# A change to a kernel

A Trainium2 kernel in raw Bass. Each change is traced through the code before it is run; then its result is given, and at the end why.

## The inputs

From the reference program:

~~~python
D_MODEL = 1024
BATCH = 1
SEQ = 512
DEPTH = 1
HEAD_DIM = 64
H_NSA = 4
H_DIL = 6
H_SB = 6
DIL_PAIRS = ((128, 1), (512, 4), (2048, 16))
N_DIL_GROUPS = len(DIL_PAIRS)
H_PER_DIL = H_DIL // N_DIL_GROUPS
CMP_LEN = 32
CMP_STRIDE = 16
CMP_HIDDEN = 128
SEL_BLOCK = 64
SEL_TOPK = 16
WIN_NSA = 512
Q_BLOCK = 128
D_FF = 4 * D_MODEL
N_SOFTMAX_HEADS = H_NSA + H_DIL
RMS_EPS = 1e-6
NEG_INF = -1e30
FORCE_BONUS = 1e4
NSA_Q_W = H_NSA * HEAD_DIM
NSA_KV_W = 6 * HEAD_DIM
NSA_GATE_W = 3 * H_NSA
DIL_W = 3 * H_DIL * HEAD_DIM
SB_W = 3 * H_SB * HEAD_DIM
D_PROJ = NSA_Q_W + NSA_KV_W + NSA_GATE_W + DIL_W + SB_W
PROJ_SPLITS = (NSA_Q_W, NSA_Q_W + NSA_KV_W, NSA_Q_W + NSA_KV_W + NSA_GATE_W,
               NSA_Q_W + NSA_KV_W + NSA_GATE_W + DIL_W)
D_CAT = (H_NSA + H_PER_DIL + H_SB) * HEAD_DIM
DEPTH_2 = 2
CHUNK = 64
N_MIXERS = 2
RWKV_HEAD = 64
RWKV_HEADS = D_MODEL // RWKV_HEAD
DECAY_LORA = 64
AAA_LORA = 64
MV_LORA = 32
GATE_LORA = 160
GN_EPS = 64e-5
CONV_WIDTH = 31
def setup_inputs(seed=0):
    out = dict(first_inputs(seed))
    for name, value in second_inputs(seed + 1).items():
        if name != "x":
            out[name + "_2"] = value
    return out
def setup_inputs(seed=0):
    import zlib
    import numpy as np
    out = dict(_drawn_inputs(seed))
    spreads = {}
    factors = {'norm_mix': 3.493,
     'qk_gain_nsa': 8.0,
     'qk_gain_dil': 8.0,
     'cmp_pe': 2.995,
     'mem_norm_g_2': 8.0,
     'norm_xattn_g_2': 8.0,
     'rwkv_w1_2': 3.434,
     'rwkv_w2_2': 3.43,
     'rwkv_ln_g_2': 3.316,
     'rwkv_ln_b_2': 8.0,
     'conv_b_in_2': 7.59,
     'conv_dw_b_2': 4.285,
     'conv_ln_g_2': 2.875,
     'conv_ln_b_2': 8.0,
     'conv_b_out_2': 5.16}
    for name, (base, spread) in spreads.items():
        noise = np.random.default_rng([zlib.crc32(name.encode()), seed]).standard_normal(out[name].shape)
        drawn = base * np.exp(spread * noise) if base else spread * noise
        out[name] = jnp.asarray(drawn.astype(out[name].dtype))
    for name, factor in factors.items():
        out[name] = (out[name] * factor).astype(out[name].dtype)
    return out
~~~

## The kernel

This version passes the check below. Parts that the changes do not touch are left out, as marked.

~~~python
from contextlib import ExitStack
import numpy as np
import concourse.bass as bass
from concourse import mybir
F32 = mybir.dt.float32
F32R = mybir.dt.float32r
ACT = mybir.ActivationFunctionType
ALU = mybir.AluOpType
AX = mybir.AxisListType
P = 128
T = 512
D = 1024
KD = D // P
HD = 64
NB = T // P
MEM = 256
RING = 4
AHEAD = 2
N_CMP = 31
# ... lines 20 to 22 left out
T_Q, T_CMP, T_KSEL, T_KWIN, T_V, T_DQ, T_DK, T_DV, T_SQ, T_SK, T_SV = 0, 2, 3, 4, 5, 6, 9, 12, 15, 18, 21
N_PROJ = 24
V_TILES = [T_V, T_DV, T_DV + 1, T_DV + 2, T_SV, T_SV + 1, T_SV + 2]
# ... lines 26 to 31 left out
VEC_SIZES = [("norm_mix", 8), ("norm_mlp", 8), ("mem_norm", 8), ("mix0", 8), ("mix1", 8),
             ("xattn0", 8), ("xattn1", 8), ("ffn0", 8), ("ffn1", 8), ("final", 8), ("mu", 48),
             ("w0", 8), ("a0", 8), ("k_k", 8), ("k_a", 8), ("r_k", 8), ("ln_g", 8), ("ln_b", 8),
             ("cb_in", 16), ("cdw", 8 * TAPS), ("cdw_b", 8), ("cln_g", 8), ("cln_b", 8), ("cb_out", 8),
             ("fdw0", 44 * 3), ("fdw1", 44 * 3), ("gains", 6)]
VEC = {}
_at = 0
for _n, _s in VEC_SIZES:
# ... lines 40 to 47 stand in the diff
    CST[_n] = _at
    _at += _s
N_CONST = _at
N_KEEP = CST["dist"]
class Signal:
    def __init__(self, nc, name):
        self.sem = nc.alloc_semaphore(name)
        self.base = 0
    def __call__(self, n):
        return self.base + n
class Core:
    def __init__(self, nc):
        self.nc = nc
        self.signals = {}
        self.tiles = 0
        self.chunk = 0
        self.first = self.limit = 0
    def tile(self, name, shape, dtype):
        self.tiles += 1
        return self.nc.sbuf_tensor(f"{name}_{self.tiles}", shape, dtype)
    def sig(self, *names):
        for n in names:
            if n not in self.signals:
                self.signals[n] = Signal(self.nc, n)
        out = [self.signals[n] for n in names]
        return out if len(out) > 1 else out[0]
    def slots(self):
        return [self.sig(f"slot{j}_loaded") for j in range(RING)]
    def vec(self, name, i):
        c = VEC[name] + i
        return self.vecs[:, c:c + 1]
# ... lines 79 to 86 left out
def load_everything(k, a):
    loaded, made, free, used, sq, ac = k.sig("loaded", "made", "bank_free", "chunk_used", "squared", "squares_added")
    with k.tile("sq0", [P, KD, T], F32) as sqt, k.nc.Block() as block:
        @block.sync
        def _(sp):
            sp.dma_start(k.x[:, :, :], a["x"]).then_inc(loaded.sem, 16)
        @block.scalar
        def _(act):
            act.dma_start(k.vecs[:, :], a["vecs"]).then_inc(loaded.sem, 16)
            act.dma_start(k.consts[:, :], a["consts"][:, 0:N_KEEP]).then_inc(loaded.sem, 16)
            act.wait_ge(loaded.sem, loaded(48))
            for m in range(KD):
                act.activation(sqt[:, m, :], k.x[:, m, :], ACT.Square).then_inc(sq.sem, 1)
# ... lines 100 to 119 left out
    k.bias = {1e-6: k.eps[:, 0:1], 64e-6: k.eps[:, 1:2], 64e-5: k.eps[:, 2:3], 1e-5: k.eps[:, 3:4], 1.0: k.eps[:, 4:5]}
# ... lines 121 to 124 left out
def open_ring(k, stack, n_chunks):
    k.raw = stack.enter_context(k.tile("raw", [P, RING, 1024], F32))
# ... lines 127 to 132 left out
        def _(sp):
            for n in range(RING + AHEAD):
                if n >= RING:
                    sp.wait_ge(lo_r.sem, lo_r(n - RING + 1))
                sp.dma_start(k.raw[:, n % RING, :], k.wall[k.first + n]).then_inc(slots[n % RING].sem, 16)
        @block.scalar
        def _(act):
            for n in range(AHEAD):
                act.wait_ge(slots[n].sem, slots[n](16))
                act.activation(k.w.hi[:, n, :], k.raw[:, n, :], ACT.Copy).then_inc(hi_r.sem, 1)
        @block.gpsimd
        def _(g):
            for n in range(AHEAD):
                g.wait_ge(hi_r.sem, hi_r(n + 1))
                g.tensor_tensor(k.w.lo[:, n, :], k.raw[:, n, :], as_float(k.w.hi[:, n, :]), ALU.subtract
                                ).then_inc(lo_r.sem, 1)
# ... lines 149 to 161 left out
def linear(k, m_tiles, kt, src, act=None, vector=None, pool=None, width=T, feed=None, unroll=False):
# ... lines 163 to 178 left out
    with nc.Block() as block:
        @block.sync
        def _(sp):
            ahead = AHEAD + RING
            def load(i, j):
                sp.wait_ge(lo_r.sem, lo_r(i * RING + (j + 1 + AHEAD)))
                s = (j + ahead) % RING
                at = k.chunk + j + ahead
# ... lines 187 to 265 left out
        def _(e):
            if feed is not None:
                feed.vector(e)
            if vector is not None:
                for i in (range(n_groups) if unroll else passes(e, n_groups, False, False)):
                    for j in range(4):
                        vector(e, i, j)
# ... lines 273 to 283 left out
def copy_out(k, out, scale=1.0, width=T):
# ... lines 285 to 289 left out
def residual(k, kt, src, per=1, bias=None, squares=True):
    used, free, added, sq, ac = k.sig("chunk_used", "bank_free", "added", "squared", "squares_added")
    with k.tile("sqr", [P, 2, T], F32) as sqt:
# ... lines 293 to 317 left out
        linear(k, KD, kt, src, vector=vector, act=act if squares_ else None, pool=pool if squares_ else None, unroll=True)
# ... lines 319 to 322 left out
class Norm:
# ... lines 324 to 327 left out
        pe.matmul(k.ps[:, 4, :], k.ones[:, :], k.squares[:, :], start=True, stop=True).then_inc(k.sig("summed").sem, 1)
    def scalar(self, act):
        k = self.k
        summed, root, whole_r, hi = k.sig("summed", "root", "normed", "fed_hi")
# ... lines 332 to 336 left out
    def vector(self, v):
        k = self.k
        root, inverse, whole_r, hi, fed = k.sig("root", "inverse", "normed", "fed_hi", "fed")
# ... lines 340 to 376 left out
class Mix:
# ... lines 378 to 381 left out
    def scalar(self, act):
        whole_r, hi = self.k.sig("normed", "fed_hi")
        for m in range(KD):
            act.wait_ge(whole_r.sem, whole_r(m + 1))
            act.activation(self.dst.hi[:, m, :], self.xm[:, m % 4, :], ACT.Copy).then_inc(hi.sem, 1)
    def vector(self, v):
# ... lines 388 to 393 left out
        for m in range(KD):
            if m >= 4:
                v.wait_ge(fed.sem, fed(m - 3))
            v.scalar_tensor_tensor(self.xm[:, m % 4, :], self.xx[:, m, :], k.vec("mu", 8 * self.i + m), self.h[:, m, :],
                                   ALU.mult, ALU.add).then_inc(whole_r.sem, 1)
# ... lines 399 to 406 left out
def gates_of(k, h, gates_w, gates, valid):
    wgl, gs, gt, gv = k.sig("gate_w_loaded", "gate_sums", "gates_made", "gates_masked")
    with k.nc.Block() as block:
        @block.tensor
        def _(pe):
            pe.wait_ge(wgl.sem, wgl(16))
            for b in range(NB):
                for m in range(KD):
                    mm = pe.matmul(k.ps[:, 4, b * 16:b * 16 + 12], h[:, m, b * P:(b + 1) * P], gates_w[:, m, :],
                                   start=(m == 0), stop=(m == KD - 1))
            mm.then_inc(gs.sem, 1)
        @block.scalar
        def _(act):
            act.wait_ge(gs.sem, gs(1))
            act.activation(gates[:, :, :], k.ps[:, 4, 0:64].rearrange("p (b g) -> p b g", b=NB)[:, :, 0:12],
                           ACT.Sigmoid).then_inc(gt.sem, 1)
        @block.vector
        def _(v):
            v.wait_ge(gt.sem, gt(1))
            v.tensor_scalar(gates[:, 0, 0:12:3], gates[:, 0, 0:12:3], valid, None, ALU.mult).then_inc(gv.sem, 1)
    wgl.base += 16
# ... lines 428 to 515 stand in the diff
            kv = pr[:, T_CMP, :].rearrange("p (n j) -> p j n", j=16)
            for half in range(2):
# ... lines 518 to 567 stand in the diff
    for h in range(4):
        for b, key in ((0, None), (1, T_KSEL), (2, T_KWIN)):
            units.append((T_Q + h // 2, h % 2, key, (0, 64 * (b == 2)), 0, SLOPES[6 + h]))
    for j in range(2):
        for g in range(3):
            units.append((T_DQ + g, j, T_DK + g, (1 + g, 64 * j), 1 + g, SLOPES[2 * g + j]))
    U = len(units)
    sc, bi, mx, ex, wt, scaled, scaled_v, tr, pt_r, pv, oe, sm, mg = k.sig(
        "scores", "biased", "maxima", "exps", "weights", "scaled_by_pool", "scaled_by_vector", "transposed", "transposed_out", "pv_done",
        "mixer_out", "small_steps", "merged_exps")
    with k.tile("sm_p", [P, U - 4, T - P], F32) as p_even, k.tile("sm_p2", [P, 2, T], F32) as p_odd, k.tile("sm_pc", [P, 2, 4, 32], F32) as p_cmp, \
          k.tile("sm_pt", [P, 3, T], F32) as pt, \
         k.tile("sm_st", [P, 2, 6, 32], F32) as st, nc.Block() as block:
        NM, L, W, E, NMM, EL = range(6)
# ... lines 582 to 593 left out
        def _(pe):
# ... lines 595 to 603 left out
            def turn(qb, u):
# ... lines 605 to 646 left out
        def _(v):
            def bias(qb, u):
# ... lines 649 to 758 left out
def stick_breaking(k, pr, vt, cat):
# ... lines 760 to 762 left out
    z_r, chain, ln_r, sp_raw, sp_r, l_r, at_raw, at_r, o_r, oe = k.sig(
        "z_ready", "softplus_steps", "softplus_log", "softplus_raw", "softplus_ready", "log_weights", "weights_raw",
        "weights_ready", "sb_out", "sb_out_taken")
    n = len(units)
    with k.tile("sb_sp", [P, 8, T], F32) as sp_t, k.tile("sb_at", [P, 8, T], F32) as at, \
# ... lines 768 to 863 left out
        def _(g):
            def strict(t):
                return g.affine_select(t, t, [[1, P]], ALU.is_ge, 0.0, base=-1, channel_multiplier=-1)
            for u in range(-4, n):
                if u + 4 < n:
                    g.wait_ge(sp_raw.sem, sp_raw(u + 5))
                    strict(sp_t[:, (u + 4) % 8, 0:P]).then_inc(sp_r.sem, 1)
# ... lines 871 to 873 left out
                strict(at[:, u % 8, 0:P]).then_inc(at_r.sem, 1)
# ... lines 875 to 879 left out
def first_block(k, a, stop):
    nc = k.nc
    with ExitStack() as outer:
        tile = lambda st, name, *shape: st.enter_context(k.tile(name, [P, *shape], F32))
        cat = tile(outer, "cat", 6, T)
        with ExitStack() as mixers:
            pr = tile(mixers, "proj", N_PROJ, T)
            far = tile(mixers, "dist", N_CONST - N_KEEP)
            gates = tile(mixers, "gates", NB, 12)
            kc = tile(mixers, "kc", 32)
            vc = tile(mixers, "vc", 64)
            dist = far[:, 0:2048].rearrange("p (a t) -> p a t", a=4)
            dist_cmp = far[:, 2048:2048 + 128].rearrange("p (a t) -> p a t", a=4)
            with ExitStack() as st:
                h = tile(st, "h", KD, T)
                gw = tile(st, "gates_w", KD, 12)
                with ExitStack() as st2:
                    hs = Split(st2, k, "h", KD, T)
                    far_loaded = k.sig("distances_loaded")
                    out = copy_out(k, pr)
                    def act(e, i, j):
                        if isinstance(i, int) and i == 0 and j == 0:
                            e.dma_start(far[:, :], a["consts"][:, N_KEEP:N_CONST]).then_inc(far_loaded.sem, 16)
                            e.dma_start(gw[:, :, :], a["w_gate"]).then_inc(k.sig("gate_w_loaded").sem, 16)
                        out(e, i, j)
                    linear(k, N_PROJ, KD, hs, act=act, feed=Norm(k, "norm_mix", hs, h))
                gates_of_valid = far[:, 2176:2177]
                with nc.Block() as block:
                    @block.vector
                    def _(v):
# ... lines 910 to 918 stand in the diff
        split_tiles(k, cat, cs, 6)
        residual(k, 6, cs)
    if stop == 1:
        return
    mlp(k)
def split_tiles(k, whole, dst, n):
    hi, lo = k.sig("fed_hi", "fed_lo")
    with k.nc.Block() as block:
        @block.scalar
        def _(act):
            for m in range(n):
                act.activation(dst.hi[:, m, :], whole[:, m, :], ACT.Copy).then_inc(hi.sem, 1)
        @block.vector
        def _(v):
            for m in range(n):
                v.wait_ge(hi.sem, hi(m + 1))
                v.tensor_tensor(dst.lo[:, m, :], whole[:, m, :], as_float(dst.hi[:, m, :]), ALU.subtract).then_inc(lo.sem, 1)
    hi.base += n
    lo.base += n
def mlp(k):
    used, free, relued, whole_r, hi, lo = k.sig("chunk_used", "bank_free", "relued", "hidden_whole", "hidden_hi", "hidden_lo")
    half = F1 // P // 2
    with ExitStack() as st:
        hs = Split(st, k, "h", KD, T)
        h = st.enter_context(k.tile("h", [P, KD, T], F32))
        hid = Split(st, k, "hidden", half, T)
        rl = st.enter_context(k.tile("relu", [P, 2, T], F32))
        sq = st.enter_context(k.tile("relu2", [P, 2, T], F32))
        def act(e, i, j):
# ... lines 948 to 951 left out
            e.activation(dyn(hid.hi, i * 4 + j), rl[:, j % 2, :], ACT.Square).then_inc(hi.sem, 1)
        def vector(e, i, j):
            e.wait_ge(relued.sem, relued(i * 4 + (j + 1)))
            e.tensor_tensor(sq[:, j % 2, :], rl[:, j % 2, :], k.ps[:, j, :], ALU.mult).then_inc(free.sem, 1)
# ... lines 956 to 964 left out
def time_mix_inputs(k, a, r, kk, vv, inner_w, inner_a, inner_g):
    nc = k.nc
    summed, root, inverse, normed, shifted, ld, mixed, sums, inner_r, xu = k.sig(
# ... lines 968 to 973 left out
            def _(pe):
                pe.matmul(k.ps[:, 4, :], k.ones[:, :], k.squares[:, :], start=True, stop=True).then_inc(summed.sem, 1)
            @block.scalar
            def _(act):
                act.wait_ge(summed.sem, summed(1))
                act.activation(k.root[:, :], k.ps[:, 4, :], ACT.Sqrt, scale=1.0 / D, bias=k.bias[1e-6]).then_inc(root.sem, 1)
# ... lines 980 to 1000 left out
            def _(sp):
                sp.dma_start(wa[:, :, :], a["lora_a"]).then_inc(ld.sem, 16)
# ... lines 1003 to 1036 left out
def low_rank_outputs(k, a, inner_w, inner_a, sg, aa):
    ld, s2, t2 = k.sig("lora_loaded", "lora_out", "lora_taken")
    with k.tile("lora_b", [P, 2, D], F32) as wb, k.nc.Block() as block:
        @block.sync
        def _(sp):
            sp.dma_start(wb[0:64, :, :], a["lora_b"][0:64, 0:2, :]).then_inc(ld.sem, 16)
# ... lines 1043 to 1053 left out
        def _(act):
            for n, (dst, bias) in enumerate(((sg, "w0"), (aa, "a0"))):
                for m in range(KD):
                    t = n * KD + m
                    act.wait_ge(s2.sem, s2(t + 1))
                    act.activation(dst[:, m, :], k.ps[:, 4 + t % 4, :], ACT.Sigmoid, bias=k.vec(bias, m)).then_inc(t2.sem, 1)
# ... lines 1060 to 1062 left out
class Pairs:
# ... lines 1064 to 1072 left out
        self.M, self.T, self.Tt, self.U, self.Mo = sb("M", 8, T), sb("T", 8, P), sb("Tt", 8, P), sb("U", 8, P), sb("Mo", 2, 8, P)
# ... lines 1074 to 1084 left out
        cut = lambda t: t.rearrange("p (c t) -> p c t", c=NB)
# ... lines 1086 to 1155 left out
        tv, tok, tokc, pr, prm, i1, t0, yc = k.sig("vec_vector", "by_token", "by_token_taken", "products", "masked",
                                                   "single_inverse", "single_turned", "y_taken")
# ... lines 1158 to 1189 left out
        pr, prm, i0, i1 = k.sig("products", "masked", "single_coupled", "single_inverse")
# ... lines 1191 to 1194 left out
        ident = k.ident.unsqueeze(1).to_broadcast([P, 4, P])
# ... lines 1196 to 1211 left out
            def _(v):
                for t in (self.S, self.Spc):
                    v.memset(t[:, :], 0.0).then_inc(self.k.sig("made").sem, 1)
                for step in range(5):
                    self.vectors_vector(v, 0, step)
                self.products_vector(v, 0)
            @block.scalar
            def _(act):
                for step in range(4):
                    self.vectors_scalar(act, 0, step)
                self.products_scalar(act, 0)
            @block.tensor
            def _(pe):
                for step in range(2):
                    self.vectors_tensor(pe, 0, step)
                self.products_tensor(pe, 0)
            @block.gpsimd
            def _(g):
                self.vectors_pool(g, 0)
# ... lines 1231 to 1233 left out
    def pair(self, p):
# ... lines 1235 to 1238 left out
        xr, xc, hr, hc, gs, gc = k.sig("ak_v", "ak_v_taken", "h_sums", "h_taken", "g_sums", "g_taken")
# ... lines 1240 to 1246 left out
        with k.nc.Block() as block:
# ... lines 1248 to 1335 left out
            def _(act):
# ... lines 1337 to 1358 left out
                for i in range(NB):
                    act.wait_ge(yr.sem, yr(i + 1))
                    act.activation(self.r[:, p, i * P:(i + 1) * P], k.ps[:, 6 + i % 2, 0:P], ACT.Copy).then_inc(yc.sem, 1)
# ... lines 1362 to 1364 left out
            def _(v):
                if more:
                    self.vectors_vector(v, p + 1, 0)
                for l in range(1, LV + 1):
                    for b in range(2):
                        if l < LV:
                            v.wait_ge(gr.sem, gr(2 * (l - 1) + b + 1))
                            v.tensor_tensor(units(Tm, b), units(Tm, b), self.bank(1 + 3 * b), ALU.add).then_inc(tu.sem, 1)
                        v.wait_ge(gtr.sem, gtr(2 * (l - 1) + b + 1))
                        v.tensor_tensor(units(Tt, b), units(Tt, b), self.bank(2 + 3 * b), ALU.add).then_inc(ttu.sem, 1)
# ... lines 1375 to 1377 left out
                v.wait_ge(hc.sem, hc(4))
                for i in range(NB):
# ... lines 1380 to 1383 left out
                    v.tensor_tensor(self.SA[:, i % 2, :], k.ps[:, 4, 0:P], self.H[:, i, :], ALU.add).then_inc(sat.sem, 1)
                    if i < NB - 1:
                        v.wait_ge(snr.sem, snr(i + 1))
                        v.wait_ge(ss.sem, ss(2 * i + 2))
                        for hh in range(2):
                            o = slice(64 * hh, 64 * hh + 64)
                            v.scalar_tensor_tensor(self.S[o, o], k.ps[o, 5, o], sm[o, 16 + i:17 + i], self.Spc[o, o],
                                                   ALU.mult, ALU.add).then_inc(st.sem, 1)
                if more:
                    self.products_vector(v, p + 1)
        for s, c in ((mo, 12), (ur, 12), (uc, 12), (gr, 10), (gtr, 12), (tu, 10), (ttu, 12), (xr, 2), (xc, 4), (hr, 2),
                     (hc, 4), (gs, 1), (gc, 4), (sar, 4), (sat, 4), (snr, 3), (st, 8), (ss, 8), (yr, 4), (yc, 4)):
            s.base += c
        if more:
# ... lines 1398 to 1449 stand in the diff
                act.wait_ge(ce.sem, ce(m + 1))
# ... lines 1451 to 1463 stand in the diff
    with ExitStack() as outer:
        tile = lambda st, name, *shape: st.enter_context(k.tile(name, [P, *shape], F32))
        r, kk, vv = (tile(outer, n, KD, T) for n in ("r", "kk", "vv"))
        inner_g, inner_w, inner_a = tile(outer, "inner_g", 2, T), tile(outer, "inner_w", T), tile(outer, "inner_a", T)
        with ExitStack() as first:
            open_ring(k, first, 3 * KD)
# ... lines 1470 to 1486 left out
def norm_memory(k, mem):
    squared, summed, root, inverse, normed = k.sig("squared", "summed", "root", "inverse", "normed")
    with k.tile("sqm", [P, KD, MEM], F32) as sq, k.nc.Block() as block:
        @block.scalar
        def _(act):
            for m in range(KD):
                act.activation(sq[:, m, :], mem[:, m, :], ACT.Square).then_inc(squared.sem, 1)
            act.wait_ge(summed.sem, summed(1))
            act.activation(k.root[:, 0:MEM], k.ps[:, 4, 0:MEM], ACT.Sqrt, scale=1.0 / D, bias=k.bias[1e-6]
                           ).then_inc(root.sem, 1)
        @block.tensor
        def _(pe):
            for m in range(KD):
                pe.wait_ge(squared.sem, squared(m + 1))
                mm = pe.matmul(k.ps[:, 4, 0:MEM], k.ones[:, :], sq[:, m, :], start=(m == 0), stop=(m == KD - 1))
            mm.then_inc(summed.sem, 1)
        @block.vector
        def _(v):
            v.wait_ge(root.sem, root(1))
            v.reciprocal(k.root[:, 0:MEM], k.root[:, 0:MEM]).then_inc(inverse.sem, 1)
            v.wait_ge(inverse.sem, inverse(1))
            for m in range(KD):
                v.scalar_tensor_tensor(mem[:, m, :], mem[:, m, :], k.vec("mem_norm", m), k.root[:, 0:MEM],
                                       ALU.mult, ALU.mult).then_inc(normed.sem, 1)
    for s, c in ((squared, KD), (summed, 1), (root, 1), (inverse, 1), (normed, KD)):
        s.base += c
def cross_attention(k, a, layer):
    nc = k.nc
    ml = k.sig("memory_loaded")
    with k.tile("km", [P, KD, MEM], F32) as km, k.tile("vt", [P, 2, D], F32) as vt:
        with k.tile("mem", [P, KD, MEM], F32) as mem, k.tile("kvm", [P, 2 * KD, MEM], F32) as kv:
            with nc.Block() as block:
                @block.sync
                def _(sp):
                    sp.dma_start(mem[:, :, :], a["mem"]).then_inc(ml.sem, 16)
                    sp.wait_ge(ml.sem, ml(16))
# ... lines 1523 to 1527 left out
            tr, te, kc = k.sig("transposed", "transposed_out", "keys_copied")
            with nc.Block() as block:
                @block.tensor
                def _(pe):
                    for n in range(4):
                        mb, half = n % 2, n // 2
                        for q in range(4):
                            mm = pe.transpose(k.ps[:, n, q * P:(q + 1) * P], kv[:, KD + 4 * half + q, mb * P:(mb + 1) * P], k.ident)
                        mm.then_inc(tr.sem, 1)
                @block.scalar
                def _(act):
                    for n in range(4):
                        act.wait_ge(tr.sem, tr(n + 1))
                        act.activation(vt[:, n % 2, (n // 2) * 512:(n // 2) * 512 + 512], k.ps[:, n, :], ACT.Copy
                                       ).then_inc(te.sem, 1)
                @block.gpsimd
                def _(g):
                    g.tensor_copy(km[:, :, :], kv[:, 0:KD, :]).then_inc(kc.sem, 1)
# ... lines 1546 to 1548 left out
        with k.tile("q", [P, KD, T], F32) as q_, k.tile("o", [P, KD, T], F32) as o_:
            with ExitStack() as st:
                h = st.enter_context(k.tile("h", [P, KD, T], F32))
                hs = Split(st, k, "h", KD, T)
                linear(k, KD, KD, hs, act=copy_out(k, q_, scale=1.0 / 16), feed=Norm(k, f"xattn{layer}", hs, h))
            sc, mx, ex, rc, wt, tr, te, po, oe = k.sig("scores", "maxima", "exps", "sums_inverted", "scaled", "transposed",
                                                       "transposed_out", "pv_done", "mixer_out")
            with k.tile("xp", [P, 4, MEM], F32) as p, k.tile("xpt", [P, 2, 2, T], F32) as pt, \
# ... lines 1557 to 1559 left out
                def _(pe):
# ... lines 1561 to 1568 left out
                    def turn(u):
                        pe.wait_ge(wt.sem, wt(u + 1))
                        if u >= 2:
                            pe.wait_ge(te.sem, te(u - 1))
                        for mb in range(2):
                            mm = pe.transpose(k.ps[:, 2 + u % 2, mb * P:(mb + 1) * P], p[:, u % 4, mb * P:(mb + 1) * P], k.ident)
                        mm.then_inc(tr.sem, 1)
# ... lines 1576 to 1708 left out
                def _(act):
                    for m in range(KD):
                        act.wait_ge(ac.sem, ac((m // 2) * 2 * V_TAPS + 2 * V_TAPS - (1 - m % 2)))
                        act.activation(y[:, m, :], k.ps[:, m % 4, :], ACT.Identity, bias=k.vec("cdw_b", m)).then_inc(ye.sem, 1)
# ... lines 1713 to 1717 left out
        me, ce, sq, va, rt, iv, n1, n2 = k.sig("gn_mean", "gn_centred", "gn_squared", "gn_var", "gn_root", "gn_inverse",
                                               "gn_scaled", "gn_shifted")
# ... lines 1720 to 1769 left out
        hs = Split(st, k, "h", KD, T)
# ... lines 1771 to 1773 left out
        tmp = st.enter_context(k.tile("ffn_t", [P, 2, T], F32))
        with nc.Block() as block:
            @block.gpsimd
            def _(g):
                g.memset(ub[:, :, 0:2], 0.0).then_inc(padz.sem, 1)
        padz.base += 1
        before = 0
# ... lines 1781 to 1822 left out
    summed, root, inverse, normed = k.sig("summed", "root", "inverse", "normed")
    with k.nc.Block() as block:
        @block.tensor
        def _(pe):
            pe.matmul(k.ps[:, 4, :], k.ones[:, :], k.squares[:, :], start=True, stop=True).then_inc(summed.sem, 1)
        @block.scalar
        def _(act):
            act.wait_ge(summed.sem, summed(1))
            act.activation(k.root[:, :], k.ps[:, 4, :], ACT.Sqrt, scale=1.0 / D, bias=k.bias[1e-6]).then_inc(root.sem, 1)
        @block.vector
        def _(v):
            v.wait_ge(root.sem, root(1))
            v.reciprocal(k.root[:, :], k.root[:, :]).then_inc(inverse.sem, 1)
            v.wait_ge(inverse.sem, inverse(1))
            for m in range(KD):
                v.scalar_tensor_tensor(k.x[:, m, :], k.x[:, m, :], k.vec("final", m), k.root[:, :],
                                       ALU.mult, ALU.mult).then_inc(normed.sem, 1)
# ... lines 1840 to 1870 left out
def build(nc, a, out, stop=None):
# ... lines 1872 to 1876 left out
    k.root = nc.alloc_sbuf_tensor("root", [P, T], F32)
    k.vecs = nc.alloc_sbuf_tensor("vecs", [P, N_VEC], F32)
    k.consts = nc.alloc_sbuf_tensor("consts", [P, N_KEEP], F32)
# ... lines 1880 to 1882 left out
    k.ps = nc.alloc_psum_tensor("ps", [P, 8, 512], F32)
    k.ident = k.cst("ident", 128)
    k.blockones = k.cst("blockones", 128)
# ... lines 1886 to 1902 left out
        def _(sp):
            sp.dma_start(out, k.x[:, :, :]).then_inc(stored.sem, 16)
            sp.wait_ge(stored.sem, stored(16))
# ... lines 1906 to 1914 left out
def layout(i):
# ... lines 1916 to 1922 left out
    cut = FFN_PARTS[0] * P
# ... lines 1924 to 1933 left out
    gains = np.concatenate([n["qk_gain_nsa"][0], n["qk_gain_dil"][0]])
# ... lines 1935 to 1950 left out
    w2 = n["cmp_w2"][0]
    return {
# ... lines 1953 to 1957 left out
        "cmp_w2": np.ascontiguousarray(np.concatenate([w2[0], w2[0], w2[1]], axis=1)),
        "cmp_pe": np.ascontiguousarray(n["cmp_pe"][0].transpose(0, 2, 1)).reshape(P, 32),
        "lora_a": np.ascontiguousarray(lora_a.reshape(KD, P, 288).transpose(1, 0, 2)),
        "lora_b": np.ascontiguousarray(lora_b.transpose(1, 0, 2)),
    }
def constants():
    p = np.arange(P)[:, None]
    q = np.arange(P)[None]
    c = {}
    c["ident"] = (p == q)
    c["blockones"] = (p // 64 == q // 64)
    c["negtri"] = -1.0 * (p >= q)
    c["m4"] = np.concatenate([p < q, p <= q, p < q, p <= q], axis=1)
    c["levels"] = np.concatenate([((p // b) % 2 == 0) & (q // b == p // b + 1) for b in (1, 2, 4, 8, 16, 32, 64)], axis=1)
    far = (p + 3 * P) - np.arange(T)[None]
    ok = [far >= 0, (far >= 0) & (far <= 128), (far >= 0) & (far % 4 == 0), (far >= 0) & (far % 16 == 0)]
    c["dist"] = np.concatenate([np.where(m, -1.0 * far, NEG) for m in ok], axis=1)
# ... lines 1975 to 1980 stand in the diff
    from concourse.bass_utils import run_bass_kernel_spmd as _run
    nc = _bacc.Bacc("TRN2", target_bir_lowering=False, num_devices=1)
    arrays, args = {}, {}
    for name, v in layout(inputs).items():
        arrays[f"in_{name}"] = v
        args[name] = nc.dram_tensor(f"in_{name}", v.shape, mybir.dt.from_np(v.dtype), kind="ExternalInput").ap()
# ... lines 1987 to 1990 left out
    return np.ascontiguousarray(y.transpose(2, 1, 0)).reshape(1, T, D)
~~~

## The check

Each version is built for the chip and then run in the instruction-level simulator with its race detector on. The run must end, and the outputs must be finite and agree with the reference within bounds. A version can fail by a data race, a semaphore race, a deadlock, NaN or inf, wrong values, a read of memory that it has not written, or a refusal by the build. The simulator fills memory that was never written with NaN and refuses most reads of bytes that still belong to an earlier tile. The race detector takes semaphore waits and drains, with what follows from them, as order. Queue order serves between TensorE's matmuls and transposes, except in the row-tile case below; on another engine it does not order a compute instruction's write after an earlier compute instruction's read, whatever the distance. It also counts as data races, when nothing orders them, two engines on one PSUM bank and 32-partition quadrant, reads included; two matmuls from different row tiles of one tiling mode into one bank and quadrant; and two Pool instructions in which different Q7 cores both read or both write the same 16 partitions, the cores being counted from each operand's start partition. A wait on an engine's compute instruction covers its earlier compute instructions. Most reads of SBUF or PSUM bytes last written under another tensor's name are refused, padding included.

## Change 1, to the kernel above

~~~diff
--- before.py
+++ after.py
@@ -40,8 +40,10 @@
     VEC[_n] = _at
     _at += _s
 N_VEC = _at
+HEAD_TILES = 10
 CONST_SIZES = [("ident", 128), ("blockones", 128), ("negtri", 128), ("m4", 512), ("levels", 7 * 128),
-               ("dist", 4 * 512), ("dist_cmp", 4 * 32), ("valid", 1)]
+               ("dist", 4 * 512), ("dist_cmp", 4 * 32), ("valid", 1),
+               ("pick", 4 * HEAD_TILES - 2), ("spread", HEAD_TILES * P), ("pick_scale", 1), ("pick_bias", 1)]
 CST = {}
 _at = 0
 for _n, _s in CONST_SIZES:
@@ -428,88 +430,97 @@
     gs.base += 1
     gt.base += 1
     gv.base += 1
-def values_by_token(k, pr, vt):
-    tr, te = k.sig("transposed", "transposed_out")
-    with k.nc.Block() as block:
+def prepare_mixers(k, a, pr, vt, far, kc, vc):
+    tiles = [(T_Q, 0), (T_Q + 1, 0)] + [(T_DQ + i, 4) for i in range(3)]
+    tiles += [(T_KSEL, 2), (T_KWIN, 3)] + [(T_DK + i, 5) for i in range(3)]
+    n, rows = len(tiles), 2 * len(tiles)
+    tr, te, sq_r, ss_r, rt_r, inv_r, sp_r, nr, qs = k.sig(
+        "transposed", "transposed_out", "squared", "heads_summed", "root", "inverse", "spread", "normed", "q_scaled")
+    ld, raw_r, hs, ge, ht, hc, out_r, c1, c2, c3, c4, c5 = k.sig(
+        "cmp_loaded", "cmp_raw", "cmp_hidden", "cmp_gelu", "cmp_turned", "cmp_turned_out", "cmp_out", "cmp_sq", "cmp_ss",
+        "cmp_rt", "cmp_inv", "cmp_done")
+    at = lambda name: CST[name] - N_KEEP
+    with k.tile("hn_sq", [P, 2, T], F32) as sq, k.tile("hn_rt", [P, 2, T], F32) as rt, \
+         k.tile("cw1", [P, 32, 128], F32) as w1, k.tile("cw2", [P, 192], F32) as w2, \
+         k.tile("cpe", [P, 32], F32) as pos, k.tile("craw", [P, 32, N_CMP], F32) as raw, \
+         k.tile("chid", [P, 2, 128], F32) as hid, k.tile("chidt", [P, 2, 32], F32) as hid_t, \
+         k.tile("ck", [P, 4, 32], F32) as tmp, k.nc.Block() as block:
+        @block.sync
+        def _(sp):
+            sp.dma_start(pos[:, :], a["cmp_pe"]).then_inc(ld.sem, 16)
+            sp.dma_start(w1[:, :, :], a["cmp_w1"]).then_inc(ld.sem, 16)
+            sp.dma_start(w2[:, :], a["cmp_w2"]).then_inc(ld.sem, 16)
         @block.tensor
         def _(pe):
-            for n, tile in enumerate(V_TILES):
-                if n >= 4:
-                    pe.wait_ge(te.sem, te(n - 3))
+            def turn(i):
+                if i >= 4:
+                    pe.wait_ge(te.sem, te(i - 3))
                 for b in range(NB):
-                    mm = pe.transpose(k.ps[:, 4 + n % 4, b * P:(b + 1) * P], pr[:, tile, b * P:(b + 1) * P], k.ident)
+                    mm = pe.transpose(k.ps[:, 4 + i % 4, b * P:(b + 1) * P], pr[:, V_TILES[i], b * P:(b + 1) * P],
+                                      k.ident)
                 mm.then_inc(tr.sem, 1)
+            for t in range(n):
+                if t < len(V_TILES):
+                    turn(t)
+                pe.wait_ge(sq_r.sem, sq_r(t + 1))
+                c = at("pick") + rows - 2 - 2 * t
+                pe.matmul(k.ps[0:rows, 0, :], far[:, c:c + rows], sq[:, t % 2, :], start=(t == 0), stop=(t == n - 1)
+                          ).then_inc(ss_r.sem, 1)
+            pe.wait_ge(raw_r.sem, raw_r(2))
+            for c in range(2):
+                o = 64 * c
+                for j in range(32):
+                    mm = pe.matmul(k.ps[0:N_CMP, 1 + c, 0:128], raw[o:o + 64, j, :], w1[o:o + 64, j, :],
+                                   start=(j == 0), stop=(j == 31))
+                mm.then_inc(hs.sem, 1)
+            pe.wait_ge(inv_r.sem, inv_r(1))
+            for t in range(n):
+                if t < 4:
+                    pe.wait_ge(te.sem, te(len(V_TILES)))
+                else:
+                    pe.wait_ge(nr.sem, nr(t - 3))
+                c = at("spread") + t * P
+                pe.matmul(k.ps[:, 4 + t % 4, :], far[0:rows, c:c + P], rt[0:rows, 1, :], start=True, stop=True
+                          ).then_inc(sp_r.sem, 1)
+                if t == 3:
+                    pe.wait_ge(ge.sem, ge(2))
+                    for c in range(2):
+                        mm = pe.transpose(k.ps[:, 3, 64 * c:64 * c + N_CMP], hid[0:N_CMP, c, :], k.ident[0:N_CMP, 0:N_CMP])
+                    mm.then_inc(ht.sem, 1)
+                if t == 5:
+                    pe.wait_ge(hc.sem, hc(1))
+                    pe.matmul(k.ps[:, 1, 0:N_CMP], w2[:, 0:128], hid_t[:, 0, 0:N_CMP], start=True, stop=True
+                              ).then_inc(out_r.sem, 1)
+                    pe.matmul(k.ps[0:N_CMP, 2, 0:64], hid_t[:, 1, 0:N_CMP], w2[:, 128:192], start=True, stop=True
+                              ).then_inc(out_r.sem, 1)
+                if t == 7:
+                    pe.wait_ge(c1.sem, c1(1))
+                    pe.matmul(k.ps[:, 3, 0:N_CMP], k.blockones, tmp[:, 1, 0:N_CMP], start=True, stop=True
+                              ).then_inc(c2.sem, 1)
         @block.scalar
         def _(act):
-            for n in range(len(V_TILES)):
-                act.wait_ge(tr.sem, tr(n + 1))
-                act.activation(vt[:, :, n, :], k.ps[:, 4 + n % 4, :].rearrange("p (b d) -> p b d", b=NB), ACT.Copy
-                               ).then_inc(te.sem, 1)
-    tr.base += len(V_TILES)
-    te.base += len(V_TILES)
-def head_norms(k, pr):
-    tiles = [(T_Q, 0, True), (T_Q + 1, 0, True), (T_KSEL, 2, False), (T_KWIN, 3, False)]
-    tiles += [(T_DQ + i, 4, True) for i in range(3)] + [(T_DK + i, 5, False) for i in range(3)]
-    sq_r, ss_r, rt_r, inv_r, nr, qs = k.sig("squared", "summed", "root", "inverse", "normed", "q_scaled")
-    n = len(tiles)
-    with k.tile("hn_sq", [P, 2, T], F32) as sq, k.tile("hn_rt", [P, 2, T], F32) as rt, \
-         k.nc.Block() as block:
-        @block.scalar
-        def _(act):
-            def square(t):
+            for t in range(n):
                 if t >= 2:
                     act.wait_ge(ss_r.sem, ss_r(t - 1))
                 act.activation(sq[:, t % 2, :], pr[:, tiles[t][0], :], ACT.Square).then_inc(sq_r.sem, 1)
-            square(0)
-            for t in range(n):
-                if t + 1 < n:
-                    square(t + 1)
-                act.wait_ge(ss_r.sem, ss_r(t + 1))
-                if t >= 2:
-                    act.wait_ge(inv_r.sem, inv_r(t - 1))
-                q = tiles[t][2]
-                act.activation(rt[:, t % 2, :], k.ps[:, t % 2, :], ACT.Sqrt, scale=1.0 if q else 1.0 / HD,
-                               bias=k.bias[64e-6 if q else 1e-6]).then_inc(rt_r.sem, 1)
-        @block.tensor
-        def _(pe):
-            for t in range(n):
-                pe.wait_ge(sq_r.sem, sq_r(t + 1))
-                if t >= 2:
-                    pe.wait_ge(rt_r.sem, rt_r(t - 1))
-                pe.matmul(k.ps[:, t % 2, :], k.blockones, sq[:, t % 2, :], start=True, stop=True).then_inc(ss_r.sem, 1)
-        @block.vector
-        def _(v):
-            for t in range(n):
-                v.wait_ge(rt_r.sem, rt_r(t + 1))
-                if t >= 2:
-                    v.wait_ge(nr.sem, nr(t - 1))
-                v.reciprocal(k.ps[:, 4 + t % 2, :], rt[:, t % 2, :]).then_inc(inv_r.sem, 1)
-                v.wait_ge(inv_r.sem, inv_r(t + 1))
-                v.scalar_tensor_tensor(pr[:, tiles[t][0], :], pr[:, tiles[t][0], :], k.vec("gains", tiles[t][1]),
-                                       k.ps[:, 4 + t % 2, :], ALU.mult, ALU.mult).then_inc(nr.sem, 1)
-        @block.gpsimd
-        def _(g):
-            for i in range(3):
-                g.tensor_scalar(pr[:, T_SQ + i, :], pr[:, T_SQ + i, :], 0.125, None, ALU.mult).then_inc(qs.sem, 1)
-    sq_r.base += n
-    ss_r.base += n
-    rt_r.base += n
-    inv_r.base += n
-    nr.base += n
-    qs.base += 3
-def compress(k, pr, w1_in, w2_in, pe_in, kc, vc):
-    ld, raw_r, hs, ge, out_r, c1, c2, c3, c4, c5 = k.sig(
-        "cmp_loaded", "cmp_raw", "cmp_hidden", "cmp_gelu", "cmp_out", "cmp_sq", "cmp_ss", "cmp_rt", "cmp_inv", "cmp_done")
-    nc = k.nc
-    with k.tile("cw1", [P, 32, 128], F32) as w1, k.tile("cw2", [P, 192], F32) as w2, \
-         k.tile("cpe", [P, 32], F32) as pos, k.tile("craw", [P, 32, N_CMP], F32) as raw, \
-         k.tile("chid", [P, 2, N_CMP], F32) as hid, k.tile("ck", [P, 4, 32], F32) as tmp, \
-         nc.Block() as block:
-        @block.sync
-        def _(sp):
-            sp.dma_start(pos[:, :], pe_in).then_inc(ld.sem, 16)
-            sp.dma_start(w1[:, :, :], w1_in).then_inc(ld.sem, 16)
-            sp.dma_start(w2[:, :], w2_in).then_inc(ld.sem, 16)
+                if t < len(V_TILES):
+                    act.wait_ge(tr.sem, tr(t + 1))
+                    act.activation(vt[:, :, t, :], k.ps[:, 4 + t % 4, :].rearrange("p (b d) -> p b d", b=NB), ACT.Copy
+                                   ).then_inc(te.sem, 1)
+            act.wait_ge(ss_r.sem, ss_r(n))
+            scale, bias = (far[0:rows, at(m):at(m) + 1] for m in ("pick_scale", "pick_bias"))
+            act.activation(rt[0:rows, 0, :], k.ps[0:rows, 0, :], ACT.Sqrt, scale=scale, bias=bias).then_inc(rt_r.sem, 1)
+            for c in range(2):
+                act.wait_ge(hs.sem, hs(c + 1))
+                act.activation(hid[0:N_CMP, c, :], k.ps[0:N_CMP, 1 + c, 0:128], ACT.Gelu_apprx_tanh).then_inc(ge.sem, 1)
+            act.wait_ge(ht.sem, ht(1))
+            act.activation(hid_t[:, :, 0:N_CMP], k.ps[:, 3, 0:128].rearrange("p (c n) -> p c n", c=2)[:, :, 0:N_CMP],
+                           ACT.Copy).then_inc(hc.sem, 1)
+            act.wait_ge(out_r.sem, out_r(1))
+            act.activation(tmp[:, 1, 0:N_CMP], k.ps[:, 1, 0:N_CMP], ACT.Square).then_inc(c1.sem, 1)
+            act.wait_ge(c2.sem, c2(1))
+            act.activation(tmp[:, 2, 0:N_CMP], k.ps[:, 3, 0:N_CMP], ACT.Sqrt, scale=1.0 / HD, bias=k.bias[1e-6]
+                           ).then_inc(c3.sem, 1)
         @block.vector
         def _(v):
             v.wait_ge(ld.sem, ld(48))
@@ -518,50 +529,30 @@
                 v.tensor_tensor(raw[:, 16 * half:16 * half + 16, :], kv[:, :, half:half + N_CMP],
                                 pos[:, 16 * half:16 * half + 16].unsqueeze(2).to_broadcast([P, 16, N_CMP]),
                                 ALU.add).then_inc(raw_r.sem, 1)
-            v.wait_ge(out_r.sem, out_r(2))
-            v.wait_ge(c1.sem, c1(1))
-            v.tensor_copy(tmp[:, 0, 0:N_CMP], k.ps[:, 2, 0:N_CMP]).then_inc(c5.sem, 1)
-            v.tensor_copy(vc[0:N_CMP, :], k.ps[0:N_CMP, 3, 0:64]).then_inc(c5.sem, 1)
+            v.wait_ge(rt_r.sem, rt_r(1))
+            v.reciprocal(rt[0:rows, 1, :], rt[0:rows, 0, :]).then_inc(inv_r.sem, 1)
+            for t in range(n):
+                v.wait_ge(sp_r.sem, sp_r(t + 1))
+                v.scalar_tensor_tensor(pr[:, tiles[t][0], :], pr[:, tiles[t][0], :], k.vec("gains", tiles[t][1]),
+                                       k.ps[:, 4 + t % 4, :], ALU.mult, ALU.mult).then_inc(nr.sem, 1)
+                if t == 7:
+                    v.wait_ge(c1.sem, c1(1))
+                    v.wait_ge(out_r.sem, out_r(2))
+                    v.tensor_copy(tmp[:, 0, 0:N_CMP], k.ps[:, 1, 0:N_CMP]).then_inc(c5.sem, 1)
+                    v.tensor_copy(vc[0:N_CMP, :], k.ps[0:N_CMP, 2, 0:64]).then_inc(c5.sem, 1)
             v.wait_ge(c3.sem, c3(1))
             v.reciprocal(tmp[:, 3, 0:N_CMP], tmp[:, 2, 0:N_CMP]).then_inc(c4.sem, 1)
             v.wait_ge(c4.sem, c4(1))
             v.scalar_tensor_tensor(kc[:, 0:N_CMP], tmp[:, 0, 0:N_CMP], k.vec("gains", 1), tmp[:, 3, 0:N_CMP],
                                    ALU.mult, ALU.mult).then_inc(c5.sem, 1)
-        @block.tensor
-        def _(pe):
-            pe.wait_ge(raw_r.sem, raw_r(2))
-            pe.wait_ge(ld.sem, ld(48))
-            for c in range(2):
-                o = 64 * c
-                for j in range(32):
-                    mm = pe.matmul(k.ps[:, c, 0:N_CMP], w1[o:o + 64, j, :], raw[o:o + 64, j, :],
-                                   start=(j == 0), stop=(j == 31))
-                mm.then_inc(hs.sem, 1)
-            pe.wait_ge(ge.sem, ge(2))
-            pe.matmul(k.ps[:, 2, 0:N_CMP], w2[:, 0:128], hid[:, 0, :], start=True, stop=True).then_inc(out_r.sem, 1)
-            pe.matmul(k.ps[0:N_CMP, 3, 0:64], hid[:, 1, :], w2[:, 128:192], start=True, stop=True).then_inc(out_r.sem, 1)
-            pe.wait_ge(c1.sem, c1(1))
-            pe.matmul(k.ps[:, 4, 0:N_CMP], k.blockones, tmp[:, 1, 0:N_CMP], start=True, stop=True).then_inc(c2.sem, 1)
-        @block.scalar
-        def _(act):
-            for c in range(2):
-                act.wait_ge(hs.sem, hs(c + 1))
-                act.activation(hid[:, c, :], k.ps[:, c, 0:N_CMP], ACT.Gelu_apprx_tanh).then_inc(ge.sem, 1)
-            act.wait_ge(out_r.sem, out_r(1))
-            act.activation(tmp[:, 1, 0:N_CMP], k.ps[:, 2, 0:N_CMP], ACT.Square).then_inc(c1.sem, 1)
-            act.wait_ge(c2.sem, c2(1))
-            act.activation(tmp[:, 2, 0:N_CMP], k.ps[:, 4, 0:N_CMP], ACT.Sqrt, scale=1.0 / HD, bias=k.bias[1e-6]
-                           ).then_inc(c3.sem, 1)
-    ld.base += 48
-    raw_r.base += 2
-    hs.base += 2
-    ge.base += 2
-    out_r.base += 2
-    c1.base += 1
-    c2.base += 1
-    c3.base += 1
-    c4.base += 1
-    c5.base += 3
+        @block.gpsimd
+        def _(g):
+            for i in range(3):
+                g.tensor_scalar(pr[:, T_SQ + i, :], pr[:, T_SQ + i, :], 0.125, None, ALU.mult).then_inc(qs.sem, 1)
+    for s, c in ((tr, len(V_TILES)), (te, len(V_TILES)), (sq_r, n), (ss_r, n), (rt_r, 1), (inv_r, 1), (sp_r, n), (nr, n),
+                 (qs, 3), (ld, 48), (raw_r, 2), (hs, 2), (ge, 2), (ht, 1), (hc, 1), (out_r, 2), (c1, 1), (c2, 1), (c3, 1),
+                 (c4, 1), (c5, 3)):
+        s.base += c
 def softmax_mixers(k, pr, vt, gates, dist, dist_cmp, kc, vc, cat):
     nc = k.nc
     units = []
@@ -910,9 +901,7 @@
                         v.wait_ge(far_loaded.sem, far_loaded(16))
                 gates_of(k, h, gw, gates, gates_of_valid)
             vt = tile(mixers, "values", NB, 7, P)
-            values_by_token(k, pr, vt)
-            head_norms(k, pr)
-            compress(k, pr, a["cmp_w1"], a["cmp_w2"], a["cmp_pe"], kc, vc)
+            prepare_mixers(k, a, pr, vt, far, kc, vc)
             stick_breaking(k, pr, vt, cat)
             softmax_mixers(k, pr, vt, gates, dist, dist_cmp, kc, vc, cat)
         cs = Split(outer, k, "cat", 6, T)
@@ -1398,52 +1387,49 @@
             self.advance_vectors()
             self.advance_products()
 def group_norm_and_gate(k, a, y, bonus, inner, z):
-    nc = k.nc
-    ld, go = k.sig("lora_loaded", "lora_out")
-    me, ce, sq, va, rt, iv, n1, n2, nd = k.sig("gn_mean", "gn_centred", "gn_squared", "gn_var", "gn_root", "gn_inverse",
-                                                "gn_scaled", "gn_shifted", "gn_done")
-    with k.tile("gwb", [P, 2, D], F32) as wb, k.tile("gsq", [P, 2, T], F32) as sqt, \
-         k.tile("grt", [P, 2, T], F32) as rtt, nc.Block() as block:
+    rows, pick_cols = 2 * KD, N_CONST - CST["pick"]
+    ld, me, ce, sq, va, rt, iv, sp_r, go, n1, n2, nd = k.sig(
+        "lora_loaded", "gn_mean", "gn_centred", "gn_squared", "gn_summed", "gn_root", "gn_inverse", "gn_spread", "lora_out",
+        "gn_scaled", "gn_shifted", "gn_done")
+    with k.tile("gwb", [P, 2, D], F32) as wb, k.tile("gpick", [P, pick_cols], F32) as picks, \
+         k.tile("gsq", [P, 2, T], F32) as sqt, k.tile("grt", [P, 2, T], F32) as rtt, k.nc.Block() as block:
         @block.sync
         def _(sp):
+            sp.dma_start(picks[:, :], a["consts"][:, CST["pick"]:N_CONST]).then_inc(ld.sem, 16)
             sp.dma_start(wb[:, :, :], a["lora_b"][:, 2:4, :]).then_inc(ld.sem, 16)
-        @block.vector
-        def _(v):
-            for m in range(KD):
-                v.wait_ge(me.sem, me(m + 1))
-                v.scalar_tensor_tensor(y[:, m, :], k.ps[:, m % 2, :], -1.0 / 64, y[:, m, :], ALU.mult, ALU.add
-                                       ).then_inc(ce.sem, 1)
-                v.wait_ge(rt.sem, rt(m + 1))
-                v.reciprocal(k.ps[:, 4, :], rtt[:, m % 2, :]).then_inc(iv.sem, 1)
-                v.wait_ge(iv.sem, iv(m + 1))
-                v.scalar_tensor_tensor(y[:, m, :], y[:, m, :], k.vec("ln_g", m), k.ps[:, 4, :], ALU.mult, ALU.mult
-                                       ).then_inc(n1.sem, 1)
-                v.wait_ge(n1.sem, n1(m + 1))
-                v.scalar_tensor_tensor(y[:, m, :], y[:, m, :], k.vec("ln_b", m), bonus[:, m, :], ALU.add, ALU.add
-                                       ).then_inc(n2.sem, 1)
-                v.wait_ge(n2.sem, n2(m + 1))
-                v.wait_ge(go.sem, go(m + 1))
-                v.tensor_tensor(z[:, m, :], y[:, m, :], k.ps[:, 5 + m % 2, :], ALU.mult).then_inc(nd.sem, 1)
         @block.tensor
         def _(pe):
-            pe.wait_ge(ld.sem, ld(16))
             def mean(m):
                 if m >= 2:
                     pe.wait_ge(ce.sem, ce(m - 1))
                 pe.matmul(k.ps[:, m % 2, :], k.blockones, y[:, m, :], start=True, stop=True).then_inc(me.sem, 1)
+            def gate(m):
+                if m >= 3:
+                    pe.wait_ge(nd.sem, nd(m - 2))
+                pe.matmul(k.ps[:, 5 + m % 3, :], wb[:, 0, m * P:(m + 1) * P], inner[:, 0, :], start=True, stop=False)
+                pe.matmul(k.ps[:, 5 + m % 3, :], wb[0:32, 1, m * P:(m + 1) * P], inner[0:32, 1, :], start=False, stop=True
+                          ).then_inc(go.sem, 1)
             mean(0)
+            mean(1)
+            pe.wait_ge(ld.sem, ld(32))
             for m in range(KD):
-                if m + 1 < KD:
-                    mean(m + 1)
+                pe.wait_ge(sq.sem, sq(m + 1))
+                c = HEAD_TILES * 2 - 2 - 2 * m
+                pe.matmul(k.ps[0:rows, 2, :], picks[:, c:c + rows], sqt[:, m % 2, :], start=(m == 0), stop=(m == KD - 1)
+                          ).then_inc(va.sem, 1)
+                if m + 2 < KD:
+                    mean(m + 2)
+            for m in range(3):
+                gate(m)
+            pe.wait_ge(iv.sem, iv(1))
+            for m in range(KD):
                 if m >= 2:
-                    pe.wait_ge(nd.sem, nd(m - 1))
-                pe.matmul(k.ps[:, 5 + m % 2, :], wb[:, 0, m * P:(m + 1) * P], inner[:, 0, :], start=True, stop=False)
-                pe.matmul(k.ps[:, 5 + m % 2, :], wb[0:32, 1, m * P:(m + 1) * P], inner[0:32, 1, :], start=False, stop=True
-                          ).then_inc(go.sem, 1)
-                pe.wait_ge(sq.sem, sq(m + 1))
-                if m >= 2:
-                    pe.wait_ge(rt.sem, rt(m - 1))
-                pe.matmul(k.ps[:, 2 + m % 2, :], k.blockones, sqt[:, m % 2, :], start=True, stop=True).then_inc(va.sem, 1)
+                    pe.wait_ge(n1.sem, n1(m - 1))
+                c = CST["spread"] - CST["pick"] + m * P
+                pe.matmul(k.ps[:, 3 + m % 2, :], picks[0:rows, c:c + P], rtt[0:rows, 1, :], start=True, stop=True
+                          ).then_inc(sp_r.sem, 1)
+                if m >= 2 and m + 1 < KD:
+                    gate(m + 1)
         @block.scalar
         def _(act):
             for m in range(KD):
@@ -1451,13 +1437,38 @@
                 if m >= 2:
                     act.wait_ge(va.sem, va(m - 1))
                 act.activation(sqt[:, m % 2, :], y[:, m, :], ACT.Square).then_inc(sq.sem, 1)
-                act.wait_ge(va.sem, va(m + 1))
+            act.wait_ge(va.sem, va(KD))
+            act.activation(rtt[0:rows, 0, :], k.ps[0:rows, 2, :], ACT.Sqrt, scale=1.0 / 64, bias=k.bias[64e-5][0:rows]
+                           ).then_inc(rt.sem, 1)
+        @block.vector
+        def _(v):
+            for m in range(KD):
+                v.wait_ge(me.sem, me(m + 1))
+                v.scalar_tensor_tensor(y[:, m, :], k.ps[:, m % 2, :], -1.0 / 64, y[:, m, :], ALU.mult, ALU.add
+                                       ).then_inc(ce.sem, 1)
+            v.wait_ge(rt.sem, rt(1))
+            v.reciprocal(rtt[0:rows, 1, :], rtt[0:rows, 0, :]).then_inc(iv.sem, 1)
+            def shift(m):
+                v.wait_ge(n1.sem, n1(m + 1))
+                v.scalar_tensor_tensor(y[:, m, :], y[:, m, :], k.vec("ln_b", m), bonus[:, m, :], ALU.add, ALU.add
+                                       ).then_inc(n2.sem, 1)
+            def gated(m):
+                v.wait_ge(n2.sem, n2(m + 1))
+                v.wait_ge(go.sem, go(m + 1))
+                v.tensor_tensor(z[:, m, :], y[:, m, :], k.ps[:, 5 + m % 3, :], ALU.mult).then_inc(nd.sem, 1)
+            for m in range(KD + 2):
+                if m < KD:
+                    v.wait_ge(sp_r.sem, sp_r(m + 1))
+                    v.scalar_tensor_tensor(y[:, m, :], y[:, m, :], k.vec("ln_g", m), k.ps[:, 3 + m % 2, :],
+                                           ALU.mult, ALU.mult).then_inc(n1.sem, 1)
+                if 1 <= m <= KD:
+                    shift(m - 1)
                 if m >= 2:
-                    act.wait_ge(iv.sem, iv(m - 1))
-                act.activation(rtt[:, m % 2, :], k.ps[:, 2 + m % 2, :], ACT.Sqrt, scale=1.0 / 64, bias=k.bias[64e-5]
-                               ).then_inc(rt.sem, 1)
-    ld.base += 16
-    for s in (me, ce, sq, va, rt, iv, n1, n2, nd, go):
+                    gated(m - 2)
+    ld.base += 32
+    for s in (rt, iv):
+        s.base += 1
+    for s in (me, ce, sq, va, sp_r, go, n1, n2, nd):
         s.base += KD
 def rwkv(k, a, ring):
     nc = k.nc
@@ -1975,6 +1986,11 @@
     far = (np.arange(NB)[None, :, None] * P + np.arange(P)[:, None, None]) - (16 * np.arange(32)[None, None] + 31)
     c["dist_cmp"] = np.where(far >= 0, -1.0 * far, NEG).reshape(P, -1)
     c["valid"] = (p >= 31)
+    u = np.arange(4 * HEAD_TILES - 2)[None] - (2 * HEAD_TILES - 2)
+    c["pick"] = (p // 64 == u)
+    c["spread"] = np.concatenate([(p == 2 * m + q // 64) for m in range(HEAD_TILES)], axis=1)
+    c["pick_scale"] = np.where(p < HEAD_TILES, 1.0, 1.0 / HD)
+    c["pick_bias"] = np.where(p < HEAD_TILES, HD * 1e-6, 1e-6)
     return np.ascontiguousarray(np.concatenate([c[m].astype(np.float32) for m, _ in CONST_SIZES], axis=1))
 def kernel(**inputs):
     import concourse.bacc as _bacc
~~~

### Trace

1. Inventory, in diff order.
- Constants: adds `pick` (38 columns), `spread` (1280), `pick_scale`, `pick_bias`; `far` grows with `N_CONST`.
- `prepare_mixers` replaces three functions. It uses banks 0 to 7, tiles sq, rt, w1, w2, pos, raw, hid, hid_t, tmp, and new signals `heads_summed`, `spread`, `cmp_turned`, `cmp_turned_out`.
- The call site passes `far`.
- `group_norm_and_gate`: bank 2 sums, banks 3 and 4 spread, banks 5 to 7 gates, a `gpick` tile, signals `gn_summed` and `gn_spread`.
- `constants()` fills the new columns.

2. Is the pick matrix right? `u = arange(38) - 18`, `pick = (p // 64 == u)`. For tile t the slice starts at 20-2-2t, so column r holds u = r-2t and row r = 2t + p//64 receives the half sum. At t=0 the slice is 18..37 and ends exactly at 38; at t=9 it is 0..19. In the group norm rows is 16, m=0 gives 18..33 and m=7 gives 4..19. Spread has `p == 2m + q//64`, which returns row 2m or 2m+1 to each half. Both index correctly.

3. Scale and bias: the first five tiles are queries (0, 1, 6, 7, 8), which are rows 0..9. `p < 10` gives scale 1 and bias 64e-6; the others get 1/64 and 1e-6. That equals the old `q` branch. Gains indices 0, 0, 4, 4, 4, 2, 3, 5, 5, 5 match the old list too.

4. Are the bytes of `far` present for PE and ACT? The DMA into `far[:, :]` copies `N_KEEP:N_CONST`, all new columns included. The printed Vector block waits `far_loaded(16)` before `gates_of`, and the distances reach later blocks by that same path. `valid` stays at 2176 because the additions follow it.

5. First PE loop. t=0: `turn(0)` writes bank 4, then sq(1), then the bank 0 matmul with start. t=4: `te(1)`, released by ACT trip 0. t=6: te(3). ACT trip t needs `ss_r(t-1)`, which is PE trip t-2, and then tr(t+1), which PE issues before it asks for sq(t+1). No cycle. The square into slot t%2 follows the matmul that read it. Bank 0 keeps one accumulation group, start at t=0 and stop at t=9; no other start lands in that bank, so its written bits survive.

6. The removed `pe.wait_ge(ld.sem, ld(48))`: does PE read w1 and w2 unordered? Vector waits `ld(48)` before either `raw_r` increment, and PE waits `raw_r(2)`. Three DMAs share the semaphore, but 48 is the full count. The order follows transitively, for w2 as well.

7. Hidden product: lhsT raw [64, 31] and rhs w1 [64, 128] give [31, 128]. c=0 uses rows 0..63 and bank 1, c=1 uses rows 64..127 and bank 2, so the two row tiles never share a bank. ACT writes hid[0:31, c, :]. The transpose takes [31, 128] with a 31 by 31 identity and gives [128, 31] at columns 0 and 64 of bank 3. The second transpose may clear bits but leaves data, as the Trainium skill's PSUM page says of `first_mm`. hid_t receives exactly columns 0..30 of both, and only those are read. w2[:, 0:128] gives keys and w2[:, 128:192] gives values, the former mathematics.

8. Second PE loop. t=0..3 wait `te(7)`, so ACT has left banks 4 to 7. t=4 waits nr(1), t=9 waits nr(6), which is Vector trip 5, the last reader of bank 5. At t=3 PE waits ge(2); ACT gets there after rt and hs(2), both earlier in PE's program. At t=5 hc(1) follows ht. Reuse of banks 1 and 2 comes after both Gelu reads through ge(2). At t=7 c1(1) depends on out_r(1), issued at t=5. The bank 3 write comes after hc(1), hence after ACT read it.

9. Could Vector block there? Trip 7 waits c1(1) and out_r(2) after raising nr(8); PE at t=7 needs only nr(4) and c1. At t=8 it needs nr(5). Vector's bank 1 read follows ACT's Square of bank 1 by c1, and bank 2 belongs to Vector then. ACT's final bank 3 read waits c2. No pair meets in a bank.

10. In-place writes of pr: ACT squares of the same tiles precede `rt_r`, which Vector awaits. PE transposes V tiles 5, 12..14, 21..23, Pool writes 15..17, Vector reads tile 2; none overlaps the normalized tiles. `rt[..., 1]` is read by PE after inv_r(1). kc's read of tmp[:, 0] follows c4(1), later on Vector than the copy, so the wait covers it.

11. Bases: tr and te 7, sq, ss, sp and nr 10, rt and inv 1, c5 3 (two copies and kc), out_r 2. All equal the increments. The old `summed` name is simply no longer advanced here.

12. Space. Estimated printed persistent bytes are about 31,160, a ring of raw, hi and lo about 49,152, then cat 12,288, pr 49,152, far 13,988, small tiles 576. During projection add h 16,384, its split 32,768 and gw 384: about 205,852 of about 212,800. Prepare adds vt 14,336 and local 31,232 instead, about 201,900. Softmax has 34,304 local, near 204,960. Stick breaking shows 32,768 of tiles, about 203,400, but its remaining tile list is left out, so that total cannot be formed. The added 5,280 bytes stay a risk there.

13. Group norm, sums. mean(0) and mean(1) use banks 0 and 1; trip m waits sq(m+1), adds to bank 2, then mean(m+2) waits ce(m+1), when bank m%2 was read. ACT squares after ce(m+1), and from m=2 after va(m-1). ACT reads bank 2 only after va(8). `picks` and `wb` are covered by ld(32), the full count of two DMAs. The bias slice has 16 rows, like the output.

14. Group norm, gates. Gates 0..2 fill banks 5..7. At PE trip m from 2 to 6, gate(m+1) waits nd(m-1), and Vector's `gated(m-2)` gives it after sp_r(m+1), already issued by that PE trip. At m=2: nd(1) needs gated(0) in Vector trip 2, which needs sp_r(3) and go(1), both issued. At m=6: gate(7) waits nd(5), gated(4) in trip 6. Vector trip 9 does gated(7) with go(8). Spread bank 3+m%2 is reused after n1(m-1), its reader.

15. Does Vector rewrite y under ACT's square? rt(1) comes after all squares, and those waited ce(8), so earlier writes are covered too. shift waits n1(m+1), gated waits n2(m+1). The mean matmuls finished by me(8). The base list gives 8 for the loops, 1 for rt and iv, 32 for ld. `gn_var` stays with the convolution code, untouched.

16. Forecast. No ordering, shape or value fault appears in the printed lines. The riskiest new access is PE's read of w1 without its own load wait, closed by `pe.wait_ge(raw_r.sem, raw_r(2))` behind Vector's `ld(48)`. The remaining doubt is SBUF space where tiles are unprinted. The version should pass.

Verdict before the run: it passes the check (chance of passing: 84 in 100).

### Result

The version passed the check.

## Why change 1 passed

A near version deadlocked:

~~~text
DeadlockException: Deadlock detected!
simulate(): machine quiescent with 42 timeline(s) still parked — deadlock:
  core 0 I-11288: parked on SemWait { wait: SyncWait { sync_type: semaphore, id: 216, ant_name: Some("gn_done"), wait_mode: sem_ge_imm, wait_value: Some(1), wait_reg: None }, receive_overhead_ns: 29 }
  core 0 I-11367: parked on SemWait { wait: SyncWait { sync_type: semaphore, id: 213, ant_name: Some("gn_spread"), wait_mode: sem_ge_imm, wait_value: Some(3), wait_reg: None }, receive_overhead_ns: 7 }
[cut]
~~~

From that version to this one:

~~~diff
--- before.py
+++ after.py
@@ -1429,6 +1429,6 @@
                 pe.matmul(k.ps[:, 3 + m % 2, :], picks[0:rows, c:c + P], rtt[0:rows, 1, :], start=True, stop=True
                           ).then_inc(sp_r.sem, 1)
-                if m >= 1 and m + 2 < KD:
-                    gate(m + 2)
+                if m >= 2 and m + 1 < KD:
+                    gate(m + 1)
         @block.scalar
         def _(act):
~~~

The place closest to breaking is the gate schedule in `group_norm_and_gate`. `gate(m)` waits `nd(m - 2)` from m = 3 on, and `nd` rises only in `gated`, which trails the scaling by two Vector trips. So `gated(0)` runs in Vector trip 2, behind `v.wait_ge(sp_r.sem, sp_r(m + 1))` with value 3. The third spread matmul is PE trip 2.

The line `if m >= 2 and m + 1 < KD:` puts `gate(3)` after that matmul in the same trip. Its `nd(1)` can then be met. The pattern holds to trip 6: `gate(7)` waits `nd(5)`, raised by `gated(4)` in Vector trip 6, which needs `sp_r(7)`, already issued by PE trip 6.

The near version had `if m >= 1 and m + 2 < KD:` with `gate(m + 2)`. There `gate(3)` came in PE trip 1, when only two spreads had been issued. PE stops at `gn_done` value 1 and Vector at `gn_spread` value 3. The message prints exactly these two: I-11288 parked on `gn_done` with wait_value 1, I-11367 on `gn_spread` with wait_value 3. The deciding rule comes from the code: each engine runs its stream in order, so a wait must not stand ahead of the instruction that its release needs.

On a chip. No chip run of this version is shown, and a pass in the simulator leaves that open.

The trace in hindsight. The forecast was right. Step 14 decided it: it ran PE trips 2 and 6 against Vector trips and found `sp_r(m+1)` already issued before each `nd(m-1)` wait, which is the margin that the near version lost. The pass settles the open space doubt of step 12, where the stick-breaking tile list is left out and the persistent total was an estimate. Step 4 also leaned on how TensorE and the scalar engine come after the `far` load; the race detector found no fault there.

To carry over. When a software-pipelined loop lets one engine issue work ahead into reused PSUM banks, find the consumer trip that frees the bank and list every wait that trip passes first. Each must be met without any instruction that the producer issues only after its own wait.
